# A change to a kernel

A Trainium2 kernel in raw Bass. Each change is traced through the code before it is run; then its result is given, and at the end why.

## The inputs

From the reference program:

~~~python
D_MODEL = 1024
BATCH = 1
SEQ = 512
DEPTH = 1
HEAD_DIM = 64
NSA_HEADS = 8
NSA_KV_GROUPS = 2
SWA_HEADS = 8
SWA_KV_GROUPS = 2
FOX_HEADS = 8
MIX_WIDTH = 8 * HEAD_DIM
N_BRANCH = 3
Q_BLOCK = 128
CMP_LEN = 32
CMP_STRIDE = 16
CMP_HIDDEN = 256
SLC_LEN = 64
SLC_TOPK = 8
NSA_WINDOW = 256
SWA_WINDOW = 128
N_BUCKETS = 32
MAX_DISTANCE = 128
D_FF = 256 * ((8 * D_MODEL // 3 + 255) // 256)
CONV_WIDTH = 3
RMS_EPS = 1e-6
NEG_INF = -1e30
FORCE_SCORE = 1e9
N_QK_GAINS = 6
KV_A = NSA_KV_GROUPS * HEAD_DIM
KV_B = SWA_KV_GROUPS * HEAD_DIM
IN_SPLITS = (
    ('a_q', NSA_HEADS * HEAD_DIM), ('a_kc', KV_A), ('a_vc', KV_A), ('a_ks', KV_A), ('a_vs', KV_A),
    ('a_kw', KV_A), ('a_vw', KV_A), ('a_gate', NSA_HEADS * 3),
    ('b_q', SWA_HEADS * HEAD_DIM), ('b_k', KV_B), ('b_v', KV_B),
    ('c_q', FOX_HEADS * HEAD_DIM), ('c_k', FOX_HEADS * HEAD_DIM), ('c_v', FOX_HEADS * HEAD_DIM),
    ('c_f', FOX_HEADS),
    ('merge', N_BRANCH * D_MODEL),
)
DEPTH_2 = 2
def setup_inputs(seed=0):
    out = dict(first_inputs(seed))
    for name, value in second_inputs(seed + 1).items():
        if name != "x":
            out[name + "_2"] = value
    return out
def setup_inputs(seed=0):
    import zlib
    import numpy as np
    out = dict(_drawn_inputs(seed))
    spreads = {}
    factors = {'qk_gain': 2.922,
     'sinks': 7.727,
     'conv_b': 3.78,
     'b_ada_2': 2.752,
     'q_scale_2': 8.0,
     'k_scale_2': 8.0,
     'sgu_ln_g_2': 25.069,
     'sgu_ln_b_2': 25.059,
     'b_spatial_2': 25.528,
     'w_branch_a_2': 3.224}
    for name, (base, spread) in spreads.items():
        noise = np.random.default_rng([zlib.crc32(name.encode()), seed]).standard_normal(out[name].shape)
        drawn = base * np.exp(spread * noise) if base else spread * noise
        out[name] = jnp.asarray(drawn.astype(out[name].dtype))
    for name, factor in factors.items():
        out[name] = (out[name] * factor).astype(out[name].dtype)
    return out
~~~

## The kernel

This version passes the check below. Parts that the changes do not touch are left out, as marked.

~~~python
from contextlib import ExitStack
import numpy as np
import concourse.bass as bass
from concourse import mybir
F32 = mybir.dt.float32
R32 = mybir.dt.float32r
ACT = mybir.ActivationFunctionType
ALU = mybir.AluOpType
AX = mybir.AxisListType
P = 128
T = 512
TT = T // P
D = 1024
DK = D // P
HD = 64
# ... lines 16 to 20 left out
FH = FT // 2
N_CMP = 31
CMP_HID = 256
L_TAB = 384
LAYERS = 2
# ... lines 26 to 29 left out
SHIFT1, SCALE1, GATE1, SHIFT2, SCALE2, GATE2 = [i * DK for i in range(6)]
# ... lines 31 to 41 left out
    ident = np.eye(P, dtype=np.float32)
    block = ((p // HD) == (c // HD)).astype(np.float32)
    win = np.where(p >= c, np.float32(MASKED), np.float32(0)).astype(np.float32)
    causal = np.zeros((P, T), np.float32)
# ... lines 46 to 75 left out
    before = (np.arange(P)[:, None] < np.arange(P)[None, :]).astype(np.float32)
# ... lines 77 to 83 left out
    side = np.arange(P) // HD
# ... lines 85 to 94 left out
        self.sem, self.n, self.eng = sem, 0, eng
# ... lines 96 to 99 left out
class Program:
    def __init__(self, nc, dram):
        self.nc, self.dram, self.previous, self.stages = nc, dram, None, 0
    def sb(self, ctx, name, shape, dtype=F32):
        return ctx.enter_context(self.nc.sbuf_tensor(f"{name}_{self.stages}", shape, dtype))
    def ps(self, ctx, name, shape):
        return ctx.enter_context(self.nc.psum_tensor(f"{name}_{self.stages}", shape, F32))
    def stage(self, *names, pool_dma=()):
        return Stage(self, names, pool_dma)
# ... lines 109 to 114 left out
        self.prog, self.names, self.pool_dma = prog, names + pool_dma, pool_dma
# ... lines 116 to 120 left out
        self.block = nc.Block()
        block = self.block.__enter__()
        before = self.prog.previous
        if before is not None and before.sems:
            @block.sync
            def _(sp):
                for name, sem in zip(before.names, before.sems):
                    if name not in before.pool_dma:
                        sp.sem_clear(sem)
        if before is not None and before.pool_dma:
            @block.gpsimd
            def _(pool):
                for name, sem in zip(before.names, before.sems):
                    if name in before.pool_dma:
                        pool.dma_reset(range(sem.num, sem.num + 1))
                        pool.sem_clear(sem)
# ... lines 137 to 153 left out
        total = [0] * self.slots
# ... lines 155 to 207 left out
        self.prog, self.cond, self.first, self.end = prog, cond, first, end
# ... lines 209 to 214 left out
        self.summed = ctx.enter_context(prog.nc.semaphore(f"ada_summed_{first}"))
# ... lines 216 to 251 left out
        cols = slice(4 * self.first, 4 * self.end)
        with prog.stage("biased") as (block, s):
            @block.tensor
            def _(pe):
                self.sum_columns(pe, self.all_rows)
# ... lines 257 to 268 left out
            def _(sp):
                for sem in self.loaded + [self.row, self.summed]:
                    sp.sem_clear(sem)
# ... lines 272 to 276 left out
        def _(act):
            for k in range(src.shape[1]):
                act.copy(hi[:, k, :], src[:, k, :]).then_inc(s["hi_ready"], 1)
        @block.vector
        def _(dve):
            for k in range(src.shape[1]):
                dve.wait_ge(s["hi_ready"], k + 1)
                dve.tensor_tensor(lo[:, k, :], src[:, k, :], hi[:, k, :].bitcast(F32), ALU.subtract)
def rows(w, k=DK):
    return w.rearrange("(k p) n -> p k n", p=P)
def vectors(prog, ring, groups, also=()):
# ... lines 288 to 304 left out
            def _(pe):
                pe.wait_ge(s["loaded"], 16 * sum(len(views) for dst, views in groups))
                for i, (dst, views) in enumerate(groups):
                    n = dst.shape[-1]
                    last = pe.transpose(bank[:, i, 0:n], lines[0:n, i, :], prog.ident[0:n, 0:n])
                last.then_inc(s["turned"], 1)
            @block.vector
            def _(dve):
                dve.wait_ge(s["turned"], 1)
                for i, (dst, views) in enumerate(groups):
                    dve.tensor_copy(dst, bank[:, i, 0:dst.shape[-1]])
def as_rows(view):
    return view.rearrange("(k p) -> k p", p=P)
ALL, LEFT, RIGHT = slice(0, P), slice(0, HD), slice(HD, P)
# ... lines 319 to 321 left out
        sq = prog.sb(ctx, "squares", [P, 2, T])
        root = prog.sb(ctx, "root", [P, T])
        rstd = prog.sb(ctx, "rstd", [P, T])
        total = prog.ps(ctx, "total", [P, T])
# ... lines 326 to 336 left out
            def _(pe):
                for k in range(DK):
                    pe.wait_ge(s["squared"], k + 1)
                    pe.matmul(total[:, :], prog.ones[:, :], sq[:, k % 2, :], start=(k == 0),
                              stop=(k == DK - 1)).then_inc(s["summed"], 1)
            @block.vector
            def _(dve):
                dve.wait_ge(s["root_ready"], 1)
                dve.reciprocal(rstd[:, :], root[:, :]).then_inc(s["rstd_ready"], 1)
                dve.wait_ge(s["rstd_ready"], 1)
                for k in range(DK):
                    dve.scalar_tensor_tensor(out=dst[:, k, :], in0=src[:, k, :], scalar=gain[:, k:k + 1],
                                             in1=rstd[:, :], op0=ALU.mult, op1=ALU.mult)
# ... lines 350 to 353 left out
        sq = prog.sb(ctx, "squares", [P, 3, T])
        gather = prog.gather
        root = prog.sb(ctx, "root", [n_rows, T])
        rstd = prog.sb(ctx, "rstd", [n_rows, T])
        total = prog.ps(ctx, "total", [n_rows, T])
# ... lines 359 to 366 left out
                act.wait_ge(s["summed"], len(tiles))
# ... lines 368 to 376 left out
                              stop=(i == len(tiles) - 1)).then_inc(s["summed"], 1)
# ... lines 378 to 394 left out
def transpose_tiles(prog, jobs, pieces=1):
    nc = prog.nc
    with ExitStack() as ctx:
        banks = prog.ps(ctx, "turned", [P, 4, T])
# ... lines 399 to 403 left out
            def _(pe):
                for j, (sources, dst) in enumerate(jobs):
                    if j >= 4:
                        pe.wait_ge(s["emptied_dve"] if j % 2 == 0 else s["emptied_act"], (j - 4) // 2 + 1)
                    for i, src in enumerate(sources):
                        last = pe.transpose(banks[:, j % 4, i * P:(i + 1) * P], src, prog.ident[:, :])
                    last.then_inc(s["turned"], 1)
            @block.vector
            def _(dve):
                for j in range(0, len(jobs), 2):
                    dve.wait_ge(s["turned"], j + 1)
                    dve.tensor_copy(jobs[j][1], bank(j)).then_inc(s["emptied_dve"], 1)
            @block.scalar
            def _(act):
                for j in range(1, len(jobs), 2):
                    act.wait_ge(s["turned"], j + 1)
                    act.copy(jobs[j][1], bank(j)).then_inc(s["emptied_act"], 1)
# ... lines 421 to 424 left out
        banks = prog.ps(ctx, "products", [P, 4, T])
# ... lines 426 to 432 left out
            def _(sp):
                ring.run_ahead(sp, end)
            @block.tensor
            def _(pe):
                for j in range(len(tiles)):
                    bank = banks[:, j % 4, :]
                    if j >= 4:
                        pe.wait_ge(s["emptied_dve"] if j % 2 == 0 else s["emptied_act"], (j - 4) // 2 + 1)
                    split.product(pe, s, 2 * j, bank, h_hi, h_lo, 0, True, False)
                    split.product(pe, s, 2 * j + 1, bank, h_hi, h_lo, 4, False, True)
# ... lines 443 to 474 left out
        turned = prog.ps(ctx, "turned", [P, 2, T])
        summed = prog.ps(ctx, "summed", [P, 2, T])
# ... lines 477 to 579 left out
                        dve.tensor_scalar(probs, probs, a, None, ALU.mult).then_inc(s["scaled"], 1)
                    else:
                        dve.tensor_scalar(probs, probs, a, x["factor"], ALU.mult, ALU.mult).then_inc(s["scaled"], 1)
# ... lines 583 to 595 left out
def unit(q, k, n, v, tile, opens, closes, bias=None, extra=None, sink=None, minus_sink=None, factor=None, first=True,
         last=True):
# ... lines 598 to 619 left out
    for which in range(2):
# ... lines 621 to 633 left out
    for part in range(2):
# ... lines 635 to 663 left out
                def _(sp):
                    for t in range(TT):
                        sp.dma_start(x_tok[:, t, :], d["x"][0, t * P:(t + 1) * P, :]).then_inc(s["loaded"], 16)
                    sp.dma_start(prog.gather[:, :], d["cst_norm"]).then_inc(s["loaded"], 16)
                    sp.wait_ge(s["loaded"], 16 * TT + 16)
                @block.gpsimd
                def _(pool):
                    pool.memset(prog.zeros[:, :], 0.0)
# ... lines 672 to 688 left out
                def _(dve):
                    for g in (0, 2, 4):
                        dve.tensor_scalar(gains[:, g:g + 1], gains[:, g:g + 1], HD ** -0.5, None, ALU.mult)
                    for l in range(LAYERS):
                        q_scale = late[:, 32 + l * SMALL + 4 * DK:32 + l * SMALL + 4 * DK + 1]
                        dve.tensor_scalar(q_scale, q_scale, HD ** -0.5, None, ALU.mult)
                @block.scalar
                def _(act):
                    act.activation(cond, cond, ACT.Silu)
# ... lines 698 to 725 left out
            def _(sp):
                ring.clear(sp)
# ... lines 728 to 822 left out
            def _(act):
                act.activation(w_tok[:, :, P:P + 3 * H], w_tok[:, :, P:P + 3 * H], ACT.Sigmoid)
# ... lines 825 to 828 left out
            def _(act):
                act.copy(near[:, :, P:3 * P], tables[:, :, T - 2 * P:T])
            @block.vector
            def _(dve):
                dve.tensor_tensor(near[:, :, 0:P], tables[:, :, T - 3 * P:T - 2 * P],
                                  prog.window.unsqueeze(1).to_broadcast([P, H, P]), ALU.add)
                for h in range(H):
                    g = w_tok[:, 0, P + 3 * h:P + 3 * h + 1]
                    dve.tensor_scalar(factors[:, h:h + 1], g, prog.seen, None, ALU.mult)
# ... lines 838 to 872 left out
        hid = prog.sb(ctx, "hid", [P, 2, 2, 2 * N_CMP])
        banks = prog.ps(ctx, "hidden", [P, 4, T])
# ... lines 875 to 877 left out
            def _(sp):
                for which in range(2):
                    sp.dma_start(w2[:, which, :, :], rows(d["cmp_w2"][0, which], 2)).then_inc(s["loaded"], 16)
                ring.run_ahead(sp, at["cmp_w1"] + 2)
# ... lines 882 to 923 left out
            def _(act):
                for j in range(4):
                    act.wait_ge(s["hidden_ready"], j + 1)
                    act.activation(hid[:, j // 2, j % 2, :], banks[:, j, 0:2 * N_CMP],
                                   ACT.Gelu_apprx_tanh).then_inc(s["gelu_ready"], 1)
# ... lines 929 to 940 left out
            def _(sp):
                sp.dma_start(sinks[:, 0, :], d["sinks"].to_broadcast([P, H])).then_inc(s["loaded"], 16)
            @block.vector
            def _(dve):
                dve.wait_ge(s["loaded"], 16)
                dve.tensor_scalar(sinks[:, 1, :], sinks[:, 0, :], -1.0, None, ALU.mult)
# ... lines 947 to 992 left out
                def _(sp):
                    sp.dma_start(fb[:, :], d["forget_bias"].rearrange("a h -> h a")).then_inc(s["loaded"], 16)
# ... lines 995 to 1003 left out
                def _(pool):
                    pool.memset(right[:, :, :], 0.0).then_inc(s["ones_ready"], 1)
                    pool.memset(left[:, :], 0.0).then_inc(s["ones_ready"], 1)
# ... lines 1007 to 1037 left out
def merge_branches(prog, ring, c0, h, oT, y, n_branch, ada=None):
# ... lines 1039 to 1042 left out
    with ExitStack() as ctx:
# ... lines 1044 to 1057 left out
        with prog.stage(*Split.SEMS, "o_rounded", "o_split", "gate_ready", "part_ready", "added",
                        "y_rounded") as (block, s):
            @block.sync
            def _(sp):
                ring.run_ahead(sp, c0 + n)
# ... lines 1063 to 1112 left out
            def _(dve):
# ... lines 1114 to 1117 left out
                def weigh(i):
                    b, m = i // DK, i % DK
                    total = whole[m]
# ... lines 1121 to 1153 left out
def residual_product(prog, ring, c0, y, xT, factor=None, ada=None):
    nc = prog.nc
    with ExitStack() as ctx:
        banks = prog.ps(ctx, "banks", [P, 4, T])
# ... lines 1158 to 1162 left out
        with prog.stage(*Split.SEMS, "added") as (block, s):
            @block.sync
            def _(sp):
                ring.run_ahead(sp, c0 + 2)
# ... lines 1167 to 1176 left out
            def _(act):
                for i in range(2 * DK):
                    if ada and i % 2 == 0:
                        ada.load(act, ADA_B + ADA_C * (i // 2 - 1))
                    split.round(act, s, i)
            @block.vector
            def _(dve):
                def add(m):
                    dve.wait_ge(s["piece_used"], 2 * m + 2)
                    scale = 1.0 if factor is None else factor[:, m:m + 1]
                    dve.scalar_tensor_tensor(out=xT[:, m, :], in0=banks[:, m % 4, :], scalar=scale, in1=xT[:, m, :],
                                             op0=ALU.mult, op1=ALU.add).then_inc(s["added"], 1)
# ... lines 1189 to 1196 left out
def conv_ffn(prog, ring, at, part, h, xT, conv_w, conv_b, ada):
# ... lines 1198 to 1202 left out
    with ExitStack() as ctx:
        hid_hi, hid_lo = [prog.sb(ctx, name, [P, FH, T], R32) for name in ("hid_hi", "hid_lo")]
        with ExitStack() as up:
# ... lines 1206 to 1218 left out
            with prog.stage(*Split.SEMS, "tap_ready", "conv_ready", "gelu_ready", "hid_ready", "hid_rounded",
                            "rest_ready", "step") as (block, s):
                @block.sync
                def _(sp):
                    ring.run_ahead(sp, c0 + (FH + 1) // 2)
# ... lines 1224 to 1234 left out
                def _(act):
                    def tap(m):
# ... lines 1237 to 1239 left out
                        act.activation(taps[:, m % 2, :], gate_ps[:, m % 2, :], ACT.Copy,
                                       scale=conv_w[:, 2, f0 + m:f0 + m + 1]).then_inc(s["tap_ready"], 1)
                    def gelu(m):
                        act.wait_ge(s["conv_ready"], m + 1)
                        act.activation(taps[:, m % 2, :], taps[:, m % 2, :], ACT.Gelu_apprx_tanh,
                                       bias=conv_b[:, f0 + m:f0 + m + 1]).then_inc(s["gelu_ready"], 1)
# ... lines 1246 to 1265 left out
                def _(dve):
# ... lines 1267 to 1281 left out
                    def rest_of_hid(m):
                        dve.wait_ge(s["hid_rounded"], m + 1)
                        dve.tensor_tensor(hid_lo[:, m, :], whole[:, m % 2, :], hid_hi[:, m, :].bitcast(F32),
                                          ALU.subtract).then_inc(s["rest_ready"], 1)
# ... lines 1286 to 1312 left out
                def _(sp):
                    ring.run_ahead(sp, c1 + DK // 2)
# ... lines 1315 to 1323 left out
                def _(act):
                    for i in range(n * DK):
                        if i % n == 0:
                            ada.load(act, ada_down + ADA_D * (i // n - 1))
                        split.round(act, s, i)
                @block.vector
                def _(dve):
                    def add(m):
                        dve.wait_ge(s["piece_used"], n * (m + 1))
                        dve.tensor_tensor(xT[:, m, :], banks[:, m % 4, :], xT[:, m, :], ALU.add).then_inc(s["added"], 1)
# ... lines 1334 to 1344 left out
EXPERTS, TOP, GROUPS, TOP_GROUPS = 64, 8, 8, 4
FF = 256
# ... lines 1347 to 1378 left out
class Experts:
    WHOLE, FIRST, SECOND = range(3)
    def __init__(self, prog, ctx, l):
# ... lines 1382 to 1386 left out
        self.shared = [d["ws_gate_2"][l], d["ws_up_2"][l], d["ws_down_2"][l]]
# ... lines 1388 to 1401 left out
                         self.routed[m][self.l, e].rearrange("(p k) n -> p (k n)", p=P)).then_inc(self.up_loaded[slot], 16)
    def load_down(self, sp, slot, e):
        sp.dma_start(self.mem[:, slot, 4 * DK * P:6 * DK * P],
                     self.routed[2][self.l, e].rearrange("(p k) n -> p (k n)", p=P)).then_inc(self.down_loaded[slot], 16)
# ... lines 1406 to 1456 stand in the diff
    n_rows = 2 * MAX_NORMED
    with ExitStack() as ctx:
        whole = prog.sb(ctx, "h_whole", [P, 2, T])
        vT = prog.sb(ctx, "vT_s", [P, T])
        sq = prog.sb(ctx, "squares", [P, 2, T])
        root = prog.sb(ctx, "root", [n_rows, T])
        rstd = prog.sb(ctx, "rstd", [n_rows, T])
        turned_sin = prog.sb(ctx, "rotated", [P, T])
        affine = prog.sb(ctx, "affine", [P, 2, SGU])
        stats = prog.sb(ctx, "stats", [P, TT, 6])
        moments = prog.sb(ctx, "moments", [P, TT, 4])
        banks = prog.ps(ctx, "products", [P, 4, T])
        turned = prog.ps(ctx, "turned", [P, 2, T])
        total = prog.ps(ctx, "total", [P, T])
# ... lines 1471 to 1489 left out
        with prog.stage(*Split.SEMS, "gather_loaded", "rope_loaded", "tables", "affine_loaded", "h_made", "h_rounded", "h_split", "emptied_dve",
                        "emptied_act", "squared", "summed", "root_ready", "rstd_ready", "spread_ready", "normed",
# ... lines 1492 to 1494 left out
            def _(sp):
# ... lines 1496 to 1498 left out
                for i, name in enumerate(("sgu_ln_g_2", "sgu_ln_b_2")):
                    sp.dma_start(affine[:, i, :], d[name][l:l + 1, :].to_broadcast([P, SGU])).then_inc(s["affine_loaded"], 16)
# ... lines 1501 to 1506 left out
            def _(pool):
                pool.memset(prog.zeros[:, :], 0.0)
            @block.tensor
            def _(pe):
                def sum_squares(n):
                    pe.wait_ge(s["squared"], n + 1)
                    first = n_rows - 2 - 2 * n
                    pe.matmul(total[0:n_rows, :], prog.gather[:, first:first + n_rows], sq[:, n % 2, :], start=(n == 0),
                              stop=(n == 4)).then_inc(s["summed"], 1)
                def spread_rstd(n):
                    pe.wait_ge(s["rstd_ready"], 1)
# ... lines 1518 to 1522 left out
                def swap_pairs(n):
                    pe.wait_ge(s["normed"], n + 1)
                    if n == 0:
                        pe.wait_ge(s["rope_loaded"], 16)
                        pe.wait_ge(s["root_ready"], 1)
                    else:
                        pe.wait_ge(s["sin_ready"], n)
                    pe.matmul(total[:, :], swap, heads[n], start=True, stop=True).then_inc(s["swapped"], 1)
# ... lines 1531 to 1569 left out
            def _(act):
# ... lines 1571 to 1579 left out
                def square(n):
                    act.wait_ge(s["emptied_dve"], by_dve[normed_at[n]])
                    if n >= 2:
                        act.wait_ge(s["summed"], n - 1)
                    act.activation(sq[:, n % 2, :], heads[n], ACT.Square).then_inc(s["squared"], 1)
                def gelu_z(t):
                    act.wait_ge(s["z_turned"], t + 1)
                    act.activation(v[:, t, :], turned[:, t % 2, :], ACT.Gelu).then_inc(s["gelu_z"], 1)
# ... lines 1588 to 1592 left out
                for i in range(1, 28):
# ... lines 1594 to 1603 left out
                    if i == 15:
                        act.wait_ge(s["summed"], 5)
                        act.activation(root[:, :], total[0:n_rows, :], ACT.Sqrt, bias=prog.eps[0:n_rows, 0:1],
                                       scale=1.0 / HD).then_inc(s["root_ready"], 1)
# ... lines 1608 to 1613 left out
                act.wait_ge(s["moments_ready"], TT)
                act.activation(moments[:, :, 2], moments[:, :, 1], ACT.Sqrt,
                               bias=prog.ln_eps[:, 0:1]).then_inc(s["z_root"], 1)
                gelu_u(3)
            @block.vector
            def _(dve):
                def make_h(k):
                    if k >= 2:
                        dve.wait_ge(s["h_split"], k - 1)
                    dve.tensor_scalar(whole[:, k % 2, :], xT[:, k, :], mod[:, SCALE1 + k:SCALE1 + k + 1],
                                      mod[:, SHIFT1 + k:SHIFT1 + k + 1], ALU.mult, ALU.add).then_inc(s["h_made"], 1)
                def rest_of_h(k):
                    dve.wait_ge(s["h_rounded"], k + 1)
                    dve.tensor_tensor(h_lo[:, k, :], whole[:, k % 2, :], h_hi[:, k, :].bitcast(F32),
                                      ALU.subtract).then_inc(s["h_split"], 1)
# ... lines 1629 to 1632 left out
                def scale(n):
# ... lines 1634 to 1636 left out
                def rotate(n):
# ... lines 1638 to 1640 left out
                    dve.tensor_tensor(turned_sin[:, :], total[:, :], sin, ALU.mult).then_inc(s["sin_ready"], 1)
# ... lines 1642 to 1646 left out
                def centre(t):
                    dve.wait_ge(s["gelu_z"], t + 1)
                    dve.bn_stats(stats[:, t, :], v[:, t, :]).then_inc(s["stats_ready"], 1)
                    dve.wait_ge(s["stats_ready"], t + 1)
                    dve.bn_aggr(moments[:, t, 0:2], stats[:, t, :]).then_inc(s["moments_ready"], 1)
                    dve.wait_ge(s["moments_ready"], t + 1)
                    dve.scalar_tensor_tensor(out=v[:, t, :], in0=v[:, t, :], scalar=moments[:, t, 0:1],
                                             in1=affine[:, 0, :], op0=ALU.subtract,
                                             op1=ALU.mult).then_inc(s["centred"], 1)
# ... lines 1656 to 1706 left out
def spatial_gating(prog, l, v, oT):
    nc, d = prog.nc, prog.dram
    with ExitStack() as ctx:
# ... lines 1710 to 1715 left out
        turned = prog.ps(ctx, "turned_w", [P, 2, T])
        wide = prog.ps(ctx, "wide", [P, 4, P])
        banks = prog.ps(ctx, "mixed", [P, 2, T])
        with prog.stage("loaded", "turned", "w_ready", "wide_ready", "b_ready", "mixed_ready", "step") as (block, s):
            @block.sync
            def _(sp):
                sp.dma_start(w_s[:, :, :], d["w_spatial_2"][l].rearrange("g i j -> i g j")).then_inc(s["loaded"], 16)
                sp.dma_start(b_s[:, :], d["b_spatial_2"][l]).then_inc(s["loaded"], 16)
                sp.dma_start(pairs[:, :], d["cst_pairs"]).then_inc(s["loaded"], 16)
# ... lines 1725 to 1746 left out
            def _(act):
                for j in range(2):
                    act.wait_ge(s["turned"], j + 1)
                    act.copy(w_sT[:, 4 * j:4 * j + 4, :].rearrange("p g i -> p (g i)"), turned[:, j, :]).then_inc(s["w_ready"], 1)
# ... lines 1751 to 1762 left out
def route_tokens(prog, experts, late_norms, mod, xT, rw, rb, shared_down, shared_down_loaded,
                 hid, sel, seat, info, plan, base):
    nc, d = prog.nc, prog.dram
    gain, shift = late_norms[:, 0, :], late_norms[:, 1, :]
# ... lines 1767 to 1771 left out
        rows_hat = prog.sb(ctx, "rows_hat", [P, TT, D])
        stats = prog.sb(ctx, "stats", [P, TT, 2, 6])
        moments = prog.sb(ctx, "moments", [P, TT, 2])
        root = prog.sb(ctx, "root", [P, TT])
        rstd = prog.sb(ctx, "rstd", [P, TT, 2])
# ... lines 1777 to 1787 left out
        to = prog.sb(ctx, "units_to", [P, 2, EXPERTS])
# ... lines 1789 to 1793 left out
        cols = prog.sb(ctx, "cols", [P, 20])
# ... lines 1795 to 1797 left out
        before, index = prog.before, prog.index
        banks = prog.ps(ctx, "banks", [P, 8, T])
# ... lines 1800 to 1820 left out
                def forward(t):
                    for m in range(DK):
                        last = pe.transpose(banks[:, 2 * t + m // 4, (m % 4) * P:(m % 4 + 1) * P],
                                            xT[:, m, t * P:(t + 1) * P], prog.ident[:, :])
                    last.then_inc(s["rows_turned"], 1)
# ... lines 1826 to 1911 left out
                def row_stats(t):
                    dve.wait_ge(s["rows_turned"], t + 1)
                    for side in range(2):
                        dve.bn_stats(stats[:, t, side, :], banks[:, 2 * t + side, :]).then_inc(s["stats_ready"], 1)
                    dve.wait_ge(s["stats_ready"], 2 * t + 2)
                    dve.bn_aggr(moments[:, t, :], stats[:, t, :, :].rearrange("p a n -> p (a n)")).then_inc(s["moments_ready"], 1)
# ... lines 1918 to 2065 left out
def routed_experts(prog, experts, seat, info, plan, base):
    nc, d = prog.nc, prog.dram
    with ExitStack() as ctx:
# ... lines 2069 to 2075 left out
        xT = prog.sb(ctx, "x_turned", [P, 2, DK, P])
        gated = prog.sb(ctx, "gated", [P, 2, FF])
        hid = prog.sb(ctx, "hid_seats", [P, 2, FF])
# ... lines 2079 to 2086 left out
        with prog.stage("matched", "found", "noted", "read_noted", "turned", "copied_dve", "copied_act",
# ... lines 2088 to 2172 left out
            def _(pe):
# ... lines 2174 to 2220 left out
                def down(r, b):
# ... lines 2222 to 2225 left out
                    for side in range(2):
                        if past(j, 1):
                            pe.wait_ge(s["y_dve"] if side == 0 else s["y_act"], j)
# ... lines 2229 to 2264 left out
            def _(act):
                def copy(r, b):
                    j = 2 * r + b
                    act.wait_ge(s["turned"], j + 1)
# ... lines 2269 to 2283 left out
                def weigh(r, b):
# ... lines 2285 to 2289 left out
                    act.activation(y[:, b, 512:1024], y_ps[:, 1, :], ACT.Copy,
                                   scale=share[:, bass.ds(j, 1)]).then_inc(s["y_act"], 1)
# ... lines 2292 to 2314 left out
            def _(dve):
                def match(r, b):
# ... lines 2317 to 2323 left out
                    for t in range(TT):
                        for i, e in enumerate(es):
                            part = ALL if b == 0 else halves[i]
# ... lines 2327 to 2343 left out
                def copy(r, b):
                    j = 2 * r + b
                    dve.wait_ge(s["turned"], j + 1)
# ... lines 2347 to 2397 left out
                    weigh(r, 0)
                    copy(r + 1, 0)
                    match(r + 2, 1)
                both(1)
# ... lines 2402 to 2435 stand in the diff
                    dve.wait_ge(s[f"loaded_{j}"], 16)
                    dve.tensor_tensor(rows_sb[:, j, 0:2, :], rows_sb[:, j, 0:2, :], rows_sb[:, j, 2:4, :],
                                      ALU.add).then_inc(s["halved"], 1)
# ... lines 2439 to 2451 stand in the diff
        rb = prog.sb(ctx, "router_bias", [P, LAYERS, EXPERTS])
        lists = prog.sb(ctx, "lists", [P, sum(LISTS)])
        prog.before, prog.count, prog.index, prog.limits, prog.steps, prog.behind, prog.absent, prog.turns = [
            lists[:, sum(LISTS[0:i]):sum(LISTS[0:i + 1])] for i in range(len(LISTS))]
        tables = [(lists[:, :], d["cst_lists"])]
        for l in range(LAYERS):
            tables += [(router[:, l, :, :], d["router_w_2"][l].rearrange("(k p) n -> p k n", p=P)),
                       (rb[:, l, :], d["router_bias_2"][l:l + 1, :].to_broadcast([P, EXPERTS]))]
        for l in range(LAYERS):
            mod = all_mod[:, 6 * DK * l:6 * DK * (l + 1)]
            small = late[:, 32 + l * SMALL:32 + (l + 1) * SMALL]
            norms = small[:, 0:4 * DK].rearrange("p (i k) -> p i k", i=4)
            qk = small[:, 4 * DK:4 * DK + 2]
            with ExitStack() as mixer:
# ... lines 2466 to 2469 left out
                with ExitStack() as heads:
# ... lines 2471 to 2477 left out
                    token_inputs(prog, ring, at, l, xT, mod, h, qk, tables if l == 0 else [], qT, kT, v_tok,
# ... lines 2479 to 2483 left out
                residual_product(prog, ring, at["w_out"], y, xT, mod[:, GATE1:GATE1 + DK])
                with prog.stage("none") as (block, s):
                    @block.sync
                    def _(sp):
                        ring.clear(sp)
            with ExitStack() as summed, ExitStack() as moe:
                shared_down = prog.sb(summed, "shared_down", [P, 2, D])
                hid = prog.sb(summed, "hid_shared", [P, 2, T])
                shared_loaded = summed.enter_context(nc.semaphore("shared_down_loaded"))
# ... lines 2493 to 2498 left out
                route_tokens(prog, experts, norms, mod, xT, router[:, l, :, :], rb[:, l, :], shared_down, shared_loaded,
                             hid, sel, seat, info, plan, base)
                routed_experts(prog, experts, seat, info, plan, base)
                with prog.stage("none") as (block, s):
                    @block.sync
# ... lines 2504 to 2527 stand in the diff
    dram["tokens"] = nc.dram_tensor("tokens", [T, D], F32, kind="Internal").ap()
    dram["results"] = nc.dram_tensor("results", [T * TOP, D], F32, kind="Internal").ap()
    with ExitStack() as ctx:
        square = prog.sb(ctx, "square", [P, CST_W])
        prog.ones = prog.sb(ctx, "ones", [P, P])
        prog.eps = prog.sb(ctx, "eps", [P, 1])
        prog.ln_eps = prog.sb(ctx, "ln_eps", [P, 1])
        prog.ident = square[:, IDENT:IDENT + P]
        prog.block_ones = square[:, BLOCK:BLOCK + P]
        prog.window = square[:, WIN:WIN + P]
        prog.causal = square[:, CAUSAL:CAUSAL + T]
        prog.seen = square[:, SEEN:SEEN + 1]
        prog.fox = square[:, FOXSEL:FOXSEL + H]
        xT = prog.sb(ctx, "xT", [P, DK, T])
        with prog.stage("loaded") as (block, s):
            @block.sync
            def _(sp):
                sp.dma_start(square[:, :], dram["cst_square"]).then_inc(s["loaded"], 16)
                sp.wait_ge(s["loaded"], 16)
            @block.gpsimd
            def _(pool):
                pool.memset(prog.ones[:, :], 1.0)
                pool.memset(prog.eps[:, :], RMS_EPS)
                pool.memset(prog.ln_eps[:, :], LN_EPS)
# ... lines 2552 to 2559 stand in the diff
          "w_in_2", "q_scale_2", "k_scale_2", "sgu_ln_g_2", "sgu_ln_b_2", "w_spatial_2", "b_spatial_2",
          "w_branch_a_2", "w_branch_b_2", "w_out_2", "ln1_g_2", "ln1_b_2", "router_w_2", "router_bias_2", "w_gate_2",
          "w_up_2", "w_down_2", "ws_gate_2", "ws_up_2", "ws_down_2", "ln2_g_2", "ln2_b_2"]
def kernel(**inputs):
# ... lines 2564 to 2568 left out
    given.update(shape_constants())
# ... lines 2570 to 2572 left out
    out = nc.dram_tensor("out_0_dram", (1, T, D), F32, kind="ExternalOutput").ap()
    build(nc, dram, out)
    return run_bass_kernel_spmd(nc, [arrays], core_ids=[0]).results[0]["out_0_dram"]
~~~

## The check

Each version is built for the chip and then run in the instruction-level simulator with its race detector on. The run must end, and the outputs must be finite and agree with the reference within bounds. A version can fail by a data race, a semaphore race, a deadlock, NaN or inf, wrong values, a read of memory that it has not written, or a refusal by the build. The simulator fills memory that was never written with NaN and refuses most reads of bytes that still belong to an earlier tile.

## Change 1, to the kernel above

~~~diff
--- before.py
+++ after.py
@@ -1406,51 +1406,6 @@
     def clear(self, sp):
         for sem in self.up_loaded + self.down_loaded:
             sp.sem_clear(sem)
-def layer_norm(prog, xT, gain, shift):
-    nc = prog.nc
-    with ExitStack() as ctx:
-        sq = prog.sb(ctx, "squares", [P, 2, T])
-        mean = prog.sb(ctx, "mean", [P, T])
-        root = prog.sb(ctx, "root", [P, T])
-        rstd = prog.sb(ctx, "rstd", [P, T])
-        total = prog.ps(ctx, "total", [P, 2, T])
-        with prog.stage("total_ready", "mean_ready", "centred", "squared", "summed", "root_ready",
-                        "rstd_ready", "scaled") as (block, s):
-            @block.tensor
-            def _(pe):
-                for k in range(DK):
-                    last = pe.matmul(total[:, 0, :], prog.ones[:, :], xT[:, k, :], start=(k == 0), stop=(k == DK - 1))
-                last.then_inc(s["total_ready"], 1)
-                for k in range(DK):
-                    pe.wait_ge(s["squared"], k + 1)
-                    pe.matmul(total[:, 1, :], prog.ones[:, :], sq[:, k % 2, :], start=(k == 0),
-                              stop=(k == DK - 1)).then_inc(s["summed"], 1)
-            @block.scalar
-            def _(act):
-                for k in range(DK):
-                    act.wait_ge(s["centred"], k + 1)
-                    if k >= 2:
-                        act.wait_ge(s["summed"], k - 1)
-                    act.activation(sq[:, k % 2, :], xT[:, k, :], ACT.Square).then_inc(s["squared"], 1)
-                act.wait_ge(s["summed"], DK)
-                act.activation(root[:, :], total[:, 1, :], ACT.Sqrt, bias=prog.ln_eps[:, 0:1],
-                               scale=1.0 / D).then_inc(s["root_ready"], 1)
-                for k in range(DK):
-                    act.wait_ge(s["scaled"], k + 1)
-                    act.activation(xT[:, k, :], xT[:, k, :], ACT.Identity, bias=shift[:, k:k + 1])
-            @block.vector
-            def _(dve):
-                dve.wait_ge(s["total_ready"], 1)
-                dve.tensor_scalar(mean[:, :], total[:, 0, :], 1.0 / D, None, ALU.mult).then_inc(s["mean_ready"], 1)
-                dve.wait_ge(s["mean_ready"], 1)
-                for k in range(DK):
-                    dve.tensor_tensor(xT[:, k, :], xT[:, k, :], mean[:, :], ALU.subtract).then_inc(s["centred"], 1)
-                dve.wait_ge(s["root_ready"], 1)
-                dve.reciprocal(rstd[:, :], root[:, :]).then_inc(s["rstd_ready"], 1)
-                dve.wait_ge(s["rstd_ready"], 1)
-                for k in range(DK):
-                    dve.scalar_tensor_tensor(out=xT[:, k, :], in0=xT[:, k, :], scalar=gain[:, k:k + 1],
-                                             in1=rstd[:, :], op0=ALU.mult, op1=ALU.mult).then_inc(s["scaled"], 1)
 def token_inputs(prog, ring, at, l, xT, mod, h, qk, tables, qT, kT, v_tok, zT, uT, v):
     nc, d = prog.nc, prog.dram
     h_hi, h_lo = h
@@ -2402,34 +2357,131 @@
                 with dve.Fori(2, end + 1) as r:
                     both(r)
                 weigh(end, 1)
-def combine(prog, shared_down, hid, shared_loaded, xT, factor):
+def combine(prog, shared_down, hid, shared_loaded, xT, factor, gain, shift, rows_of_norm, out):
     nc, d = prog.nc, prog.dram
     results = d["results"].rearrange("(t p r) n -> t p r n", p=P, r=TOP)
     half_r = TOP // 2
     with ExitStack() as ctx:
         rows_sb = prog.sb(ctx, "rows_sb", [P, 2 * TT, half_r, D])
-        banks = prog.ps(ctx, "turned_sum", [P, DK, T])
-        with prog.stage(*[f"loaded_{j}" for j in range(2 * TT)], "halved", "paired", "turned") as (block, s):
+        rows_hat = prog.sb(ctx, "rows_hat", [P, 2, D])
+        stats = prog.sb(ctx, "stats", [P, TT, 2, 6])
+        moments = prog.sb(ctx, "moments", [P, TT, 2])
+        root = prog.sb(ctx, "root", [P, TT])
+        rstd = prog.sb(ctx, "rstd", [P, TT, 2])
+        if out is not None:
+            norm_rows = prog.sb(ctx, "norm_rows", [P, 2, D])
+            done_rows = prog.sb(ctx, "done_rows", [P, 2, D])
+        banks = prog.ps(ctx, "banks", [P, 8, T])
+        with prog.stage(*[f"loaded_{j}" for j in range(2 * TT)], "halved", "paired", "turned", "updated", "rows_made",
+                        "stats_ready", "moments_ready", "root_ready", "rstd_ready", "offset_ready", "normalised",
+                        "backed", "applied", "norm_loaded", "scaled", "finished", "stored") as (block, s):
+            nought = prog.causal[0:1, :]
+            def sums(t, m):
+                return banks[:, 2 * (t % 2) + m // 4, (m % 4) * P:(m % 4 + 1) * P]
+            def tile(t):
+                return slice(t * P, (t + 1) * P)
             @block.sync
             def _(sp):
                 for j in range(2 * TT):
                     t, part = j // 2, j % 2
                     sp.dma_start(rows_sb[:, j, :, :],
                                  results[t, :, part * half_r:(part + 1) * half_r, :]).then_inc(s[f"loaded_{j}"], 16)
+                    if out is not None and j == 1:
+                        for i in range(2):
+                            sp.dma_start(norm_rows[:, i, :], rows_of_norm[i].to_broadcast([P, D])).then_inc(
+                                s["norm_loaded"], 16)
+                if out is not None:
+                    for t in range(TT):
+                        sp.wait_ge(s["finished"], t + 1)
+                        sp.dma_start(out[0, tile(t), :], done_rows[:, t % 2, :]).then_inc(s["stored"], 16)
+                    sp.wait_ge(s["stored"], 16 * TT)
             @block.tensor
             def _(pe):
-                pe.wait_ge(shared_loaded, 16)
-                for m in range(DK):
-                    for k in range(2):
-                        pe.matmul(banks[:, m, :], shared_down[:, k, m * P:(m + 1) * P], hid[:, k, :], start=(k == 0),
-                                  stop=False)
-                for j in range(2 * TT):
-                    t, part = j // 2, j % 2
-                    cols = slice(t * P, (t + 1) * P)
+                def shared(t):
+                    if t >= 2:
+                        pe.wait_ge(s["updated"], DK * (t - 1))
+                    for side in range(2):
+                        pe.matmul(banks[:, 2 * (t % 2) + side, :], nought[:, 0:P], nought, start=True, stop=False)
+                    for m in range(DK):
+                        for k in range(2):
+                            pe.matmul(sums(t, m), shared_down[:, k, m * P:(m + 1) * P], hid[:, k, tile(t)],
+                                      start=False, stop=False)
+                def add(t, part):
+                    j = 2 * t + part
                     pe.wait_ge(s["paired"], j + 1)
                     for m in range(DK):
-                        pe.matmul(banks[:, m, cols], rows_sb[:, j, 0, m * P:(m + 1) * P], prog.ident[:, :],
-                                  start=False, stop=(j == 2 * TT - 1)).then_inc(s["turned"], 1)
+                        pe.matmul(sums(t, m), rows_sb[:, j, 0, m * P:(m + 1) * P], prog.ident[:, :], start=False,
+                                  stop=(part == 1 and m % 4 == 3)).then_inc(s["turned"], 1)
+                def forward(t):
+                    if t >= 1:
+                        pe.wait_ge(s["normalised"], 2 * t)
+                    for m in range(DK):
+                        pe.wait_ge(s["updated"], DK * t + m + 1)
+                        last = pe.transpose(banks[:, 4 + m // 4, (m % 4) * P:(m % 4 + 1) * P], xT[:, m, tile(t)],
+                                            prog.ident[:, :])
+                        if m % 4 == 3:
+                            last.then_inc(s["rows_made"], 1)
+                def back(t):
+                    if out is not None:
+                        return
+                    for m in range(DK):
+                        if m % 4 == 0:
+                            pe.wait_ge(s["normalised"], 2 * t + m // 4 + 1)
+                            if t >= 1:
+                                pe.wait_ge(s["applied"], DK * t)
+                        last = pe.transpose(banks[:, 6 + m // 4, (m % 4) * P:(m % 4 + 1) * P],
+                                            rows_hat[:, t % 2, m * P:(m + 1) * P], prog.ident[:, :])
+                        if m % 4 == 3:
+                            last.then_inc(s["backed"], 1)
+                pe.wait_ge(shared_loaded, 16)
+                shared(0)
+                shared(1)
+                add(0, 0)
+                add(0, 1)
+                for t in range(1, TT):
+                    add(t, 0)
+                    forward(t - 1)
+                    add(t, 1)
+                    back(t - 1)
+                    if t + 1 < TT:
+                        shared(t + 1)
+                forward(TT - 1)
+                back(TT - 1)
+            @block.scalar
+            def _(act):
+                for t in range(TT):
+                    act.wait_ge(s["moments_ready"], t + 1)
+                    act.activation(root[:, t:t + 1], moments[:, t, 1:2], ACT.Sqrt,
+                                   bias=prog.ln_eps[:, 0:1]).then_inc(s["root_ready"], 1)
+                    act.wait_ge(s["offset_ready"], t + 1)
+                    if out is not None and t >= 2:
+                        act.wait_ge(s["finished"], t - 1)
+                    for side in range(2):
+                        act.activation(rows_hat[:, t % 2, side * 512:(side + 1) * 512], banks[:, 4 + side, :],
+                                       ACT.Identity, bias=rstd[:, t, 1:2],
+                                       scale=rstd[:, t, 0:1]).then_inc(s["normalised"], 1)
+                    if out is None:
+                        for m in range(DK if t < TT - 1 else 4):
+                            if m % 4 == 0:
+                                act.wait_ge(s["backed"], 2 * t + m // 4 + 1)
+                            act.activation(xT[:, m, tile(t)], banks[:, 6 + m // 4, (m % 4) * P:(m % 4 + 1) * P],
+                                           ACT.Identity, bias=shift[:, m:m + 1],
+                                           scale=gain[:, m:m + 1]).then_inc(s["applied"], 1)
+            def finish_rows(eng, t):
+                eng.wait_ge(s["normalised"], 2 * t + 2)
+                if t >= 2:
+                    eng.wait_ge(s["stored"], 16 * (t - 1))
+                eng.tensor_tensor(done_rows[:, t % 2, :], rows_hat[:, t % 2, :], norm_rows[:, 0, :],
+                                  ALU.mult).then_inc(s["scaled"], 1)
+                eng.wait_ge(s["scaled"], t + 1)
+                eng.tensor_tensor(done_rows[:, t % 2, :], done_rows[:, t % 2, :], norm_rows[:, 1, :],
+                                  ALU.add).then_inc(s["finished"], 1)
+            if out is not None:
+                @block.gpsimd
+                def _(pool):
+                    pool.wait_ge(s["norm_loaded"], 32)
+                    for t in range(TT - 1):
+                        finish_rows(pool, t)
             @block.vector
             def _(dve):
                 def pair(j):
@@ -2439,13 +2491,45 @@
                     dve.wait_ge(s["halved"], j + 1)
                     dve.tensor_tensor(rows_sb[:, j, 0, :], rows_sb[:, j, 0, :], rows_sb[:, j, 1, :],
                                       ALU.add).then_inc(s["paired"], 1)
-                for j in range(2 * TT):
-                    pair(j)
-                for m in range(DK):
-                    dve.wait_ge(s["turned"], DK * (2 * TT - 1) + m + 1)
-                    dve.scalar_tensor_tensor(out=xT[:, m, :], in0=banks[:, m, :], scalar=factor[:, m:m + 1],
-                                             in1=xT[:, m, :], op0=ALU.mult, op1=ALU.add)
-def second_block(prog, xT, all_mod, late):
+                def update(t):
+                    for m in range(DK):
+                        if m % 4 == 0:
+                            dve.wait_ge(s["turned"], DK * (2 * t + 1) + m + 4)
+                        dve.scalar_tensor_tensor(out=xT[:, m, tile(t)], in0=sums(t, m), scalar=factor[:, m:m + 1],
+                                                 in1=xT[:, m, tile(t)], op0=ALU.mult, op1=ALU.add).then_inc(s["updated"], 1)
+                def row_stats(t):
+                    for side in range(2):
+                        dve.wait_ge(s["rows_made"], 2 * t + side + 1)
+                        dve.bn_stats(stats[:, t, side, :], banks[:, 4 + side, :]).then_inc(s["stats_ready"], 1)
+                    dve.wait_ge(s["stats_ready"], 2 * t + 2)
+                    dve.bn_aggr(moments[:, t, :],
+                                stats[:, t, :, :].rearrange("p a n -> p (a n)")).then_inc(s["moments_ready"], 1)
+                def row_scale(t):
+                    dve.wait_ge(s["moments_ready"], t + 1)
+                    dve.wait_ge(s["root_ready"], t + 1)
+                    dve.reciprocal(rstd[:, t, 0:1], root[:, t:t + 1]).then_inc(s["rstd_ready"], 1)
+                    dve.wait_ge(s["rstd_ready"], t + 1)
+                    dve.scalar_tensor_tensor(out=rstd[:, t, 1:2], in0=moments[:, t, 0:1], scalar=-1.0,
+                                             in1=rstd[:, t, 0:1], op0=ALU.mult, op1=ALU.mult).then_inc(s["offset_ready"], 1)
+                pair(0)
+                pair(1)
+                for t in range(1, TT):
+                    pair(2 * t)
+                    update(t - 1)
+                    pair(2 * t + 1)
+                    row_stats(t - 1)
+                    row_scale(t - 1)
+                update(TT - 1)
+                row_stats(TT - 1)
+                row_scale(TT - 1)
+                if out is not None:
+                    finish_rows(dve, TT - 1)
+                else:
+                    dve.wait_ge(s["backed"], 2 * TT)
+                    for m in range(4, DK):
+                        dve.tensor_scalar(xT[:, m, tile(TT - 1)], banks[:, 7, (m % 4) * P:(m % 4 + 1) * P],
+                                          gain[:, m:m + 1], shift[:, m:m + 1], ALU.mult, ALU.add)
+def second_block(prog, xT, all_mod, late, out):
     nc, d = prog.nc, prog.dram
     with ExitStack() as ctx:
         router = prog.sb(ctx, "router", [P, LAYERS, DK, EXPERTS])
@@ -2504,24 +2588,13 @@
                     def _(sp):
                         experts.clear(sp)
                 moe.close()
-                combine(prog, shared_down, hid, shared_loaded, xT, mod[:, GATE2:GATE2 + DK])
+                combine(prog, shared_down, hid, shared_loaded, xT, mod[:, GATE2:GATE2 + DK], norms[:, 2, :],
+                        norms[:, 3, :], [d["ln2_g_2"][l:l + 1, :], d["ln2_b_2"][l:l + 1, :]],
+                        out if l == LAYERS - 1 else None)
                 with prog.stage("none") as (block, s):
                     @block.sync
                     def _(sp):
                         sp.sem_clear(shared_loaded)
-            layer_norm(prog, xT, norms[:, 2, :], norms[:, 3, :])
-def store(prog, xT, out):
-    nc = prog.nc
-    with ExitStack() as ctx:
-        x_tok = prog.sb(ctx, "x_tok", [P, TT, D])
-        transpose_tiles(prog, [([xT[:, m, t * P:(t + 1) * P] for m in range(4 * j, 4 * j + 4)],
-                                x_tok[:, t, j * 512:(j + 1) * 512]) for t in range(TT) for j in range(2)])
-        with prog.stage("stored") as (block, s):
-            @block.sync
-            def _(sp):
-                for t in range(TT):
-                    sp.dma_start(out[0, t * P:(t + 1) * P, :], x_tok[:, t, :]).then_inc(s["stored"], 16)
-                sp.wait_ge(s["stored"], 16 * TT)
 def build(nc, dram, out):
     prog = Program(nc, dram)
     dram["scratch"] = nc.dram_tensor("scratch", [H, P * L_TAB], F32, kind="Internal").ap()
@@ -2552,8 +2625,7 @@
         mod = prog.sb(ctx, "all_mod", [P, 6 * DK * LAYERS])
         late = prog.sb(ctx, "late", [P, 32 + LAYERS * SMALL])
         first_block(prog, xT, mod, late)
-        second_block(prog, xT, mod, late)
-        store(prog, xT, out)
+        second_block(prog, xT, mod, late, out)
         prog.finish()
 INPUTS = ["x", "rel_bias", "norm_mix", "norm_ffn", "w_in", "forget_bias", "qk_gain", "cmp_pos", "cmp_w1", "cmp_w2",
           "sinks", "w_branch", "w_out", "w_gate", "w_up", "conv_w", "conv_b", "w_down", "c_2", "w_ada_2", "b_ada_2",
~~~

### Trace

1. The hunks, in order.
- `layer_norm` is deleted: its SBUF tiles, its two-bank `total`, and its eight semaphores go.
- `combine` gains `gain, shift, rows_of_norm, out`. New SBUF tiles are `rows_hat`, `stats`, `moments`, `root`, `rstd`, and in the last layer `norm_rows` and `done_rows`. PSUM becomes `banks` [P,8,T]: 0-3 sums (two per parity of t), 4-5 forward turns, 6-7 back turns. The stage has 25 semaphores.
- SP loads the norm rows and stores the output per token tile. PE is split into `shared`, `add`, `forward` and `back`. ACT does root, normalise and apply. Pool runs `finish_rows` for t=0..2 when `out` is given.
- DVE gets `update`, `row_stats`, `row_scale`, and either `finish_rows(dve, 3)` or the last four applies.
- `second_block` and `build` pass `out`; `store` is deleted.

2. Space. `rows_sb` is 8·4·1024·4 = 128 KiB and is old. New are `rows_hat` 8 KiB, under 300 B of statistics, and in the last layer 16 KiB more. With `xT` 16, `shared_down` 8, `hid` 4, `router` 4 and the constants, the visible sum is near 190 KiB, against about 208 KiB usable. PSUM is eight banks of 2 KiB, exactly full, as the old `[P, DK, T]` was.

3. Opening of a sum bank: does `nought` give zeros? `pe.matmul(banks[:, 2 * (t % 2) + side, :], nought[:, 0:P], nought, start=True, stop=False)` multiplies row 0 of `causal`, with K=1. The product is zero if columns 0 to 127 of that row are zero, whatever finite value stands later. The array starts as `np.zeros((P, T))`; its fill lines are left out, so this stays with the printed zeros. The write spans the bank, so every column's bit is set and the later `start=False` matmuls add. The Trainium skill's PSUM page says a first-flag clears only its own bank's bits on the written quadrants, so four open banks do not disturb each other.

4. Reads of the sums. Each `add` raises `turned` by 8. `update(0)` waits 8·1+0+4 = 12 for bank 0, which is reached when m=3 of `add(0,1)`, the matmul with `stop`, is done; it waits 16 for bank 1. `update(1)` waits 28 and 32; `update(3)` waits 60 and 64, the final total. While DVE reads bank 0, PE may write bank 1, a different bank. Reuse: `shared(2)` waits `updated` 8 and `shared(3)` waits 16, each the full `update(t-2)`.

5. Forward turns. `forward(0)` waits `updated` 1..8 and raises `rows_made` at m=3 and m=7. `row_stats(0)` waits 1 and 2. `forward(1)` waits `normalised` 2, `forward(3)` waits 6: ACT's reads of banks 4-5 are over, and DVE's `bn_stats` precede those through `stats_ready`, `moments_ready`, `root_ready`, `offset_ready`. `row_scale` waits `rstd_ready` before it rereads `rstd`, so the same-engine dependence has a wait.

6. Back turns, first layer. `back(t)` waits `normalised` 2t+1 and 2t+2, and `applied` 8t, so banks 6-7 are free. ACT's write of `rows_hat[:, t % 2, :]` at t=2 follows its own wait for `backed` 2, so PE's read of slot 0 is finished. At t=3 ACT applies m=0..3 from bank 6 after `backed` 7; DVE waits `backed` 8 and reads bank 7. Columns and banks are disjoint.

7. Cycle check. PE at t=1 runs `add(1,0)` (needs `paired` 3), `forward(0)` (needs `update(0)`), `add(1,1)` (needs `paired` 4). DVE runs `pair(2)`, `update(0)`, `pair(3)`, `row_stats(0)`, `row_scale(0)`. No edge turns back. At t=3 in the last layer ACT waits `finished` 2, from Pool's t=0 and 1, which depend only on earlier tiles. No deadlock shows.

8. Last layer, `stored`. SP runs `sp.wait_ge(s["finished"], t + 1)` and then a DMA with `.then_inc(s["stored"], 16)`. No wait on `stored` stands between the DMAs, so store 1 can be issued while store 0 is in flight. Pool at t=2 runs `eng.wait_ge(s["stored"], 16 * (t - 1))`, that is 16. Must that 16 come from store 0? The DMA page of the Trainium skill says a DMA's engines post their increments independently, and that two DMAs in flight on one semaphore can fill a count between them before the first has landed. So part of store 0 plus part of store 1 can meet 16. Pool then writes `done_rows[:, 0, :]`, which store 0 may still read. Nothing else orders Pool's t=2 behind store 0: `normalised` 6 depends on `finished` at most 1, not on a store. The wait for 32 at DVE's t=3 has the same form with store 2.

9. Last layer, `scaled` and `finished`. Pool raises both for t=0..2 and DVE raises both for t=3. Is DVE ordered behind Pool's t=2? DVE waits `normalised` 8, which needs ACT's `finished` 2 only, and `stored` 32, which stores 0 and 1 meet. So DVE's t=3 multiply may run beside Pool's t=2 multiply. Then `scaled` goes from 2 to 3 by DVE's increment, and Pool's `eng.wait_ge(s["scaled"], t + 1)` for 3 passes while its own multiply is unfinished; its add would read `done_rows` slot 0 early.

10. `finished` likewise. DVE's add waits `scaled` 4, so all of Pool's multiplies are over, but Pool's t=2 add need not be. DVE's increment can then be the third one, SP's wait for 3 passes, and tile 2 is stored while Pool still writes it. Elsewhere the code has one semaphore per producer in `emptied_dve` and `emptied_act`; here no such split closes it.

11. `norm_rows`: Pool waits `norm_loaded` 32, the total of both loads. DVE has no such wait in `finish_rows(dve, 3)`, but it needs `stored` 32, which cannot be full unless Pool, past `norm_loaded`, has finished at least one tile. That operand is covered.

12. Removed waits: the final `sp.wait_ge(s["stored"], 16 * TT)` is kept within the new stage, a total that only all four stores give. Pool touches SBUF only, so its operands are legal.

13. Weighing. Layout, counts for PSUM, and order in the first layer hold. The faults are all in the last layer: intermediate counts of `stored` that two stores in flight can meet, and `scaled` and `finished` raised by both Pool and DVE with no order between t=2 and t=3. The earliest is Pool's wait for `stored` 16. The data overlaps on `done_rows` follow from these waits. On a likely schedule Pool and the stores are well ahead, so values may come out right; a detector that judges order should report the semaphores. The forecast is a semaphore race.

Verdict before the run: it fails with a semaphore race (chance of passing: 17 in 100).

### Result

The version failed with a semaphore race.

~~~text
SemaphoreRace: Pool (I-24975) waits for semaphore $108 stored_61 >= 16, which can be met by SP (I-24714) (incremented it to 16) and also by SP (I-24716) (incremented it to 32): on hardware the wait may pass after either.
~~~

## Trying a fix

Step 8 found it: the Pool wait for `stored_61` >= 16 is the one at t=2, and SP's I-24714 and I-24716 are likely stores 0 and 1, reaching 16 and 32. Steps 9 and 10's shared `scaled` and `finished` are mended too.

~~~diff
--- before.py
+++ after.py
@@ -2375,5 +2375,6 @@
         with prog.stage(*[f"loaded_{j}" for j in range(2 * TT)], "halved", "paired", "turned", "updated", "rows_made",
                         "stats_ready", "moments_ready", "root_ready", "rstd_ready", "offset_ready", "normalised",
-                        "backed", "applied", "norm_loaded", "scaled", "finished", "stored") as (block, s):
+                        "backed", "applied", "norm_loaded", "scaled", "finished", "scaled_dve", "finished_dve",
+                        "stored_0", "stored_1") as (block, s):
             nought = prog.causal[0:1, :]
             def sums(t, m):
@@ -2393,7 +2394,11 @@
                 if out is not None:
                     for t in range(TT):
-                        sp.wait_ge(s["finished"], t + 1)
-                        sp.dma_start(out[0, tile(t), :], done_rows[:, t % 2, :]).then_inc(s["stored"], 16)
-                    sp.wait_ge(s["stored"], 16 * TT)
+                        if t < TT - 1:
+                            sp.wait_ge(s["finished"], t + 1)
+                        else:
+                            sp.wait_ge(s["finished_dve"], 1)
+                        sp.dma_start(out[0, tile(t), :], done_rows[:, t % 2, :]).then_inc(s[f"stored_{t % 2}"], 16)
+                    for i in range(2):
+                        sp.wait_ge(s[f"stored_{i}"], 8 * TT)
             @block.tensor
             def _(pe):
@@ -2469,12 +2474,13 @@
                                            scale=gain[:, m:m + 1]).then_inc(s["applied"], 1)
             def finish_rows(eng, t):
+                own, n = ("", t + 1) if t < TT - 1 else ("_dve", 1)
                 eng.wait_ge(s["normalised"], 2 * t + 2)
                 if t >= 2:
-                    eng.wait_ge(s["stored"], 16 * (t - 1))
+                    eng.wait_ge(s[f"stored_{t % 2}"], 16 * (t // 2))
                 eng.tensor_tensor(done_rows[:, t % 2, :], rows_hat[:, t % 2, :], norm_rows[:, 0, :],
-                                  ALU.mult).then_inc(s["scaled"], 1)
-                eng.wait_ge(s["scaled"], t + 1)
+                                  ALU.mult).then_inc(s["scaled" + own], 1)
+                eng.wait_ge(s["scaled" + own], n)
                 eng.tensor_tensor(done_rows[:, t % 2, :], done_rows[:, t % 2, :], norm_rows[:, 1, :],
-                                  ALU.add).then_inc(s["finished"], 1)
+                                  ALU.add).then_inc(s["finished" + own], 1)
             if out is not None:
                 @block.gpsimd
~~~

Each `stored_0` or `stored_1` wait for 16 precedes the `finished` or `finished_dve` increment that releases the second store of its parity, so that store cannot meet it. `scaled` and `finished` now count Pool alone, and DVE has its own pair. The final waits of 32 each cover all four stores. The stage grows from 25 to 28 semaphores, which likely fits. A hidden second fault is the main risk, but a pass is likely. Chance of passing: 88 in 100.

The patched version passed the check.

The run confirms that the patched version passes the check; it was not run on a chip. The patch cures the fault: each parity of `done_rows` has its own store semaphore, and Pool and DVE have separate `scaled` and `finished` counts. Stores 0 and 1 may still overlap, so what it gives up is three more semaphores. No run tested the `scaled_dve` and `finished_dve` split alone; the need for it rests on the reading of the code in steps 9 and 10.

## Why change 1 failed

The deciding rule is on the DMA page of the Trainium skill: each engine of a DMA posts its own increment, so two DMAs in flight on one semaphore can fill an intermediate count before the first has landed. A later increment is harmless only if it is ordered after the wait or after the increments that the wait counted.

Before the change, the deleted `store` gave every token tile its own part of `x_tok`, `[P, TT, D]`. No slot was reused, and only the total `16 * TT` was awaited.

By that skill page a chip could be harmed too: Pool might overwrite rows that store 0 is still reading. How often that would happen was not run.

The trace in hindsight. The forecast was right, and step 8 decided it.

Steps 9 and 10 named a second fault, `scaled` and `finished` raised by both Pool and DVE. The message does not show it, and no run showed it alone. The patched version lacks it.

The conclusion of step 11 still holds there by another count: DVE's wait for `stored_1` at 16 needs store 1, which follows Pool's `finished` 2 and so Pool's wait for `norm_loaded`.

Step 3 rested on left-out fill lines of `causal`; the patched version keeps `nought` and passes, which settles it for the simulator.

To carry over. When a change waits for part of a DMA semaphore's total, check that each later DMA on that semaphore is ordered after the wait or after the increments that the wait counts. Make the same check where a wait takes part of the total of a counter that two engines raise.
